# Routed experts: slot numbering inside the shared 128-row expert tiles, with a descending number row for every second expert rank

A Trainium2 kernel in raw Bass, reviewed for correctness before it was run.

## The reference

~~~python
import jax, jax.numpy as jnp
from jax import lax
import numpy as np
D_MODEL = 1024
BATCH = 1
SEQ = 128
DEPTH = 1
DEC_BATCH = 1
DEC_SEQ = 256
PAST_LEN = 128
GRID_W = 64
D_CONV = 512
CONV_W = 3
N_GLA_HEADS = 4
HEAD_DK = 128
HEAD_DV = 128
D_GLA_K = N_GLA_HEADS * HEAD_DK
D_GLA_V = N_GLA_HEADS * HEAD_DV
GLA_RANK = 16
GLA_GATE_NORM = 16.0
GLA_CHUNK = 64
N_EXPERTS = 64
TOP_K = 8
D_EXPERT = 256
D_SHARED = 256
ROUTED_SCALE = 2.5
EPS = 1e-6
SPLIT_SIZES = (D_CONV, D_CONV, D_CONV, D_GLA_K, D_GLA_K, D_GLA_V, D_GLA_V, GLA_RANK, GLA_RANK, D_MODEL, D_MODEL)
D_IN_PROJ = sum(SPLIT_SIZES)
kernel_name = "hybrid_diffusion_conv_gla_moe_step"
def rmsnorm(x, w):
    x32 = x.astype(jnp.float32)
    y = x32 * lax.rsqrt(jnp.mean(x32 * x32, axis=-1, keepdims=True) + EPS)
    return y.astype(x.dtype) * w
def conv3_rows(u, conv_w, conv_b, rows, row_len):
    bsz, l, ch = u.shape
    r = u.reshape(bsz, rows, row_len, ch)
    p = jnp.pad(r, ((0, 0), (0, 0), (1, 1), (0, 0)))
    y = (conv_w[0] * p[:, :, 0:row_len] + conv_w[1] * p[:, :, 1:row_len + 1]
         + conv_w[2] * p[:, :, 2:row_len + 2] + conv_b)
    return y.reshape(bsz, l, ch)
def gla_chunked(q, k, v, log_a, s0):
    bsz, nh, l, dk = q.shape
    dv = v.shape[-1]
    c = GLA_CHUNK
    n = l // c
    f32 = jnp.float32
    q = q.astype(f32).reshape(bsz, nh, n, c, dk)
    k = k.astype(f32).reshape(bsz, nh, n, c, dk)
    v = v.astype(f32).reshape(bsz, nh, n, c, dv)
    bcum = jnp.cumsum(log_a.astype(f32).reshape(bsz, nh, n, c, dk), axis=3)
    mask = jnp.tril(jnp.ones((c, c), dtype=bool))
    diff = bcum[:, :, :, :, None, :] - bcum[:, :, :, None, :, :]
    decay = jnp.exp(jnp.where(mask[:, :, None], diff, -jnp.inf))
    scores = jnp.sum(q[:, :, :, :, None, :] * k[:, :, :, None, :, :] * decay, axis=-1)
    o_intra = jnp.einsum('bhnij,bhnje->bhnie', scores, v)
    b_last = bcum[:, :, :, -1, :]
    k_tail = k * jnp.exp(b_last[:, :, :, None, :] - bcum)
    u = jnp.einsum('bhncd,bhnce->bhnde', k_tail, v)
    a_chunk = jnp.exp(b_last)
    def step(s, inp):
        a, uu = inp
        return a[..., None] * s + uu, s
    s_final, s_starts = lax.scan(step, s0.astype(f32),
                                 (jnp.moveaxis(a_chunk, 2, 0), jnp.moveaxis(u, 2, 0)))
    s_starts = jnp.moveaxis(s_starts, 0, 2)
    o_inter = jnp.einsum('bhncd,bhnde->bhnce', q * jnp.exp(bcum), s_starts)
    o = (o_intra + o_inter).reshape(bsz, nh, l, dv)
    return o, s_final
def to_heads(t, hd):
    bsz, l, _ = t.shape
    return t.reshape(bsz, l, N_GLA_HEADS, hd).transpose(0, 2, 1, 3)
def gla_mixer(q, k, v, g_out, lr_f, lr_b, w_decay, b_decay, gla_norm_w, s0_f, s0_b):
    bsz, l, _ = q.shape
    qh = to_heads(q, HEAD_DK) * (HEAD_DK ** -0.5)
    kh = to_heads(k, HEAD_DK)
    vh = to_heads(v, HEAD_DV)
    la_f = to_heads(jax.nn.log_sigmoid((lr_f @ w_decay[0] + b_decay[0]).astype(jnp.float32)) / GLA_GATE_NORM, HEAD_DK)
    la_b = to_heads(jax.nn.log_sigmoid((lr_b @ w_decay[1] + b_decay[1]).astype(jnp.float32)) / GLA_GATE_NORM, HEAD_DK)
    o_f, s_f = gla_chunked(qh, kh, vh, la_f, s0_f)
    flip = lambda t: jnp.flip(t, axis=2)
    o_b, s_b = gla_chunked(flip(qh), flip(kh), flip(vh), flip(la_b), s0_b)
    o = o_f + flip(o_b)
    o = o * lax.rsqrt(jnp.mean(o * o, axis=-1, keepdims=True) + EPS)
    o = o.astype(q.dtype) * gla_norm_w[None, :, None, :]
    o = o.transpose(0, 2, 1, 3).reshape(bsz, l, D_GLA_V)
    return o * jax.nn.silu(g_out), s_f.astype(q.dtype), s_b.astype(q.dtype)
def moe(h, w_router, b_router, w_gate_e, w_up_e, w_down_e, w_gate_s, w_up_s, w_down_s):
    bsz, l, d = h.shape
    t = h.reshape(bsz * l, d)
    scores = jax.nn.sigmoid((t @ w_router).astype(jnp.float32))
    _, idx = lax.top_k(scores + b_router.astype(jnp.float32), TOP_K)
    sel = jnp.take_along_axis(scores, idx, axis=-1)
    wts = sel / jnp.sum(sel, axis=-1, keepdims=True) * ROUTED_SCALE
    combine = jnp.sum(jax.nn.one_hot(idx, N_EXPERTS, dtype=jnp.float32) * wts[..., None], axis=1)
    hg = jnp.einsum('td,edf->tef', t, w_gate_e)
    hu = jnp.einsum('td,edf->tef', t, w_up_e)
    act = jax.nn.silu(hg) * hu * combine[..., None].astype(t.dtype)
    routed = jnp.einsum('tef,efd->td', act, w_down_e)
    shared = (jax.nn.silu(t @ w_gate_s) * (t @ w_up_s)) @ w_down_s
    return (routed + shared).reshape(bsz, l, d)
def trunk_layer(x, cond, rows, row_len, s0_f, s0_b, p):
    (w_mod, b_mod, norm1_w, w_in, conv_w, conv_b, w_decay, b_decay, gla_norm_w,
     w_br_conv, w_br_gla, w_out, norm2_w, w_router, b_router,
     w_gate_e, w_up_e, w_down_e, w_gate_s, w_up_s, w_down_s) = p
    mod = (jax.nn.silu(cond) @ w_mod + b_mod)[:, None, :]
    sh1, sc1, g1, sh2, sc2, g2 = jnp.split(mod, 6, axis=-1)
    h = rmsnorm(x, norm1_w) * (1 + sc1) + sh1
    points = np.cumsum(SPLIT_SIZES)[:-1].tolist()
    (u_in, gate_b, gate_c, q, k, v, g_out, lr_f, lr_b,
     gate_br_conv, gate_br_gla) = jnp.split(h @ w_in, points, axis=-1)
    y_conv = gate_b * conv3_rows(gate_c * u_in, conv_w, conv_b, rows, row_len)
    y_gla, s_f, s_b = gla_mixer(q, k, v, g_out, lr_f, lr_b, w_decay, b_decay, gla_norm_w, s0_f, s0_b)
    merged = (jax.nn.sigmoid(gate_br_conv) * (y_conv @ w_br_conv)
              + jax.nn.sigmoid(gate_br_gla) * (y_gla @ w_br_gla))
    x = x + g1 * (merged @ w_out)
    h2 = rmsnorm(x, norm2_w) * (1 + sc2) + sh2
    x = x + g2 * moe(h2, w_router, b_router, w_gate_e, w_up_e, w_down_e, w_gate_s, w_up_s, w_down_s)
    return x, s_f, s_b
def setup_inputs(seed: int = 0) -> dict:
    key = jax.random.key(seed)
    ks = jax.random.split(key, 32)
    nrm = lambda i, shape, s: jax.random.normal(ks[i], shape, jnp.float32) * s
    L = DEPTH
    return {
        "x_prompt": nrm(0, (BATCH, SEQ, D_MODEL), 1.0),
        "x_sample": nrm(1, (DEC_BATCH, DEC_SEQ, D_MODEL), 1.0),
        "state_gla": nrm(2, (DEC_BATCH, DEPTH, 2, N_GLA_HEADS, HEAD_DK, HEAD_DV), 0.5),
        "c": nrm(3, (DEC_BATCH, D_MODEL), 1.0),
        "c_ctx": nrm(4, (D_MODEL,), 1.0),
        "w_mod": nrm(5, (L, D_MODEL, 6 * D_MODEL), 0.5 * D_MODEL ** -0.5),
        "b_mod": nrm(6, (L, 6 * D_MODEL), 0.02),
        "norm1_w": 1.0 + nrm(7, (L, D_MODEL), 0.02),
        "w_in": nrm(8, (L, D_MODEL, D_IN_PROJ), D_MODEL ** -0.5),
        "conv_w": nrm(9, (L, CONV_W, D_CONV), CONV_W ** -0.5),
        "conv_b": nrm(10, (L, D_CONV), 0.02),
        "w_decay": nrm(11, (L, 2, GLA_RANK, D_GLA_K), GLA_RANK ** -0.5),
        "b_decay": nrm(12, (L, 2, D_GLA_K), 0.1),
        "gla_norm_w": 1.0 + nrm(13, (L, N_GLA_HEADS, HEAD_DV), 0.02),
        "w_br_conv": nrm(14, (L, D_CONV, D_MODEL), D_CONV ** -0.5),
        "w_br_gla": nrm(15, (L, D_GLA_V, D_MODEL), D_GLA_V ** -0.5),
        "w_out": nrm(16, (L, D_MODEL, D_MODEL), D_MODEL ** -0.5),
        "norm2_w": 1.0 + nrm(17, (L, D_MODEL), 0.02),
        "w_router": nrm(18, (L, D_MODEL, N_EXPERTS), D_MODEL ** -0.5),
        "b_router": nrm(19, (L, N_EXPERTS), 0.01),
        "w_gate_e": nrm(20, (L, N_EXPERTS, D_MODEL, D_EXPERT), D_MODEL ** -0.5),
        "w_up_e": nrm(21, (L, N_EXPERTS, D_MODEL, D_EXPERT), D_MODEL ** -0.5),
        "w_down_e": nrm(22, (L, N_EXPERTS, D_EXPERT, D_MODEL), D_EXPERT ** -0.5),
        "w_gate_s": nrm(23, (L, D_MODEL, D_SHARED), D_MODEL ** -0.5),
        "w_up_s": nrm(24, (L, D_MODEL, D_SHARED), D_MODEL ** -0.5),
        "w_down_s": nrm(25, (L, D_SHARED, D_MODEL), D_SHARED ** -0.5),
        "final_norm_w": 1.0 + nrm(26, (D_MODEL,), 0.02),
    }
def reference(x_prompt, x_sample, state_gla, c, c_ctx, w_mod, b_mod, norm1_w, w_in, conv_w, conv_b,
              w_decay, b_decay, gla_norm_w, w_br_conv, w_br_gla, w_out, norm2_w, w_router, b_router,
              w_gate_e, w_up_e, w_down_e, w_gate_s, w_up_s, w_down_s, final_norm_w):
    y_p = x_prompt
    y_s = x_sample
    ctx_len = x_prompt.shape[1]
    rows = x_sample.shape[1] // GRID_W
    s_zero = jnp.zeros((x_prompt.shape[0], N_GLA_HEADS, HEAD_DK, HEAD_DV), x_prompt.dtype)
    ctx_cond = c_ctx[None, :]
    new_states = []
    for l in range(DEPTH):
        p = (w_mod[l], b_mod[l], norm1_w[l], w_in[l], conv_w[l], conv_b[l], w_decay[l], b_decay[l],
             gla_norm_w[l], w_br_conv[l], w_br_gla[l], w_out[l], norm2_w[l], w_router[l], b_router[l],
             w_gate_e[l], w_up_e[l], w_down_e[l], w_gate_s[l], w_up_s[l], w_down_s[l])
        y_p, s_f, s_b = trunk_layer(y_p, ctx_cond, 1, ctx_len, s_zero, s_zero, p)
        new_states.append(jnp.stack([s_f, s_b], axis=1))
        y_s, _, _ = trunk_layer(y_s, c, rows, GRID_W, state_gla[:, l, 0], state_gla[:, l, 1], p)
    new_state_gla = jnp.stack(new_states, axis=1)
    y_prompt = rmsnorm(y_p, final_norm_w)
    y_sample = rmsnorm(y_s, final_norm_w)
    return (y_prompt, y_sample, new_state_gla)
_drawn_inputs = setup_inputs
def setup_inputs(seed=0):
    import zlib
    import numpy as np
    out = dict(_drawn_inputs(seed))
    spreads = {}
    factors = {'state_gla': 7.984,
     'conv_b': 21.588,
     'gla_norm_w': 17.115,
     'final_norm_w': 21.423,
     'norm2_w': 4.194}
    for name, (base, spread) in spreads.items():
        noise = np.random.default_rng([zlib.crc32(name.encode()), seed]).standard_normal(out[name].shape)
        drawn = base * np.exp(spread * noise) if base else spread * noise
        out[name] = __import__('jax').numpy.asarray(drawn.astype(out[name].dtype))
    for name, factor in factors.items():
        out[name] = (out[name] * factor).astype(out[name].dtype)
    return out
~~~

## The kernel before

This version passed the check below.

Parts that the change does not touch are left out, as marked.

~~~python
from contextlib import ExitStack
import concourse.bass as bass
from concourse import mybir
F32 = mybir.dt.float32
BF16 = mybir.dt.bfloat16
I32 = mybir.dt.int32
U8 = mybir.dt.uint8
ALU = mybir.AluOpType
ACT = mybir.ActivationFunctionType
AX = mybir.AxisListType
P = 128
D = 1024
KT = D // P
CTX = 128
LAT = 256
TOK = CTX + LAT
NT = TOK // P
SEQ_OF = [0, 1, 1]
ROWS = 128
GRID = 64
DC = 512
CT = DC // P
NH = 4
CHUNK = 64
NCH = TOK // CHUNK
RANK = 16
GATE_NORM = 16.0
NE = 64
TOPK = 8
DE = 256
ROUTED_SCALE = 2.5
EPS = 1e-6
CLAMP = 80.0 * GATE_NORM
C_U, C_GB, C_GC, C_Q, C_K, C_V, C_GO, C_LR = (512 * i for i in range(8))
C_GBC = C_LR + 2 * RANK
C_GBG = C_GBC + D
UNITS = 5
UNIT = 2048
NXS = 6
FAR = 8192.0
BIG, MIDDLE = 8, 24
def plan_quads():
# ... lines 43 to 46 left out
    n = len(big) + len(pairs)
    return [big.pop(0) if -(-i * BIG // n) < -(-(i + 1) * BIG // n) else pairs.pop(0) for i in range(n)]
QUADS = plan_quads()
NQ = len(QUADS)
NARROW = NE - (MIDDLE - BIG)
SCAN = {0: [0, 1, 2, 3, 4, 5], 1: [1, 0, 5, 4, 3, 2]}
LAST = {0: CHUNK - 1, 1: 0}
MID = {0: CHUNK // 2 - 1, 1: CHUNK // 2}
# ... lines 55 to 69 left out
ROW_JOBS = [(name, s, i, r + 32 * i, part) for pair in ((("bg1", 0, 1), ("bb", 64, 1)), (("ba", 0, 2), ("bg2", 64, 2)))
# ... lines 71 to 102 left out
def program(nc, x_prompt, x_sample, state_gla, c, c_ctx, w_mod, b_mod, norm1_w, w_in, conv_w, conv_b,
# ... lines 104 to 113 left out
    for n, j in enumerate(jobs):
        bank_of[j] = n % 6 if n < early else (n - early) % 8 if n < late else late_bank[n - late]
        turn_of[j] = taken[bank_of[j]]
        taken[bank_of[j]] += 1
    h2_dram = nc.dram_tensor("h2_rows", [TOK, D], F32).ap()
    rows_dram = nc.dram_tensor("expert_rows", [TOK * TOPK, D], F32).ap()
    with ExitStack() as ctx:
        def sem(name):
            return ctx.enter_context(nc.semaphore(name))
        SIZE = 53200
        arena = ctx.enter_context(nc.sbuf_tensor("arena", [P, SIZE], F32))
        banks = [ctx.enter_context(nc.psum_tensor(f"bank{i}", [P, 512], F32)) for i in range(8)]
# ... lines 126 to 196 left out
        a_h2 = take(3072)
        qry_f = at(a_h2, 2, NH, TOK)
        norm2_rows = at(a_h2, 512)
        h2 = at(a_h2, NT, D)
        y_shared = h2
        a_x = take(4096)
        xn = at(a_x, NT, D)
        states = at(a_x, 2 * NH, 4, P)
        g2_rows = at(take(2048), 2, D)
        def score_tile(n):
            return at(a_x + 3 * NE * n, NT, NE)
        scores, biased, rest, chosen, rank = (score_tile(n) for n in range(5))
        top8 = at(a_x + 3 * NE * 5, NT, 8)
        weight_sum = at(a_x + 3 * NE * 5 + 24, NT)
        key_row = at(a_x + 3584, NE)
        key_col = at(a_x + 3648, 1)
        rank_col = at(a_x + 3649, 1)
        above = at(a_x + 3712, NE)
        below = at(a_x + 3776, NE)
        perm = at(a_x + 3840, NE)
        act_h = at(a_x + 2048, NT, DE)
        actT_h = at(a_x + 2048 + 768, NT, DE)
        x_g = [at(a, D) for a in (a_x, a_x + D)]
        y_e = [at(a, D) for a in (a_x + 2 * D, a_x + 3 * D)]
        a_rows = take(1536)
        mod_rows = at(a_rows, 3, 512)
        vals = at(a_rows, NT, NE, 4)
        onehot = at(a_rows + 768, 2, NT, ROWS)
        a_z = take(512)
        wr = at(a_z, KT, NE)
        restart = at(take(TOK), TOK)
        mask = [arena[:, a:a + TOK // 4].bitcast(U8) for a in (take(TOK // 4), take(TOK // 4))]
        sel = at(take(2 * P), 2, P)
        rows_in = at(take(P), P)
        eye32 = at(take(32), 32)
        modT = at(take(96), 4, 4, 2)
        cols = at(take(44), 44)
        scale1 = at(take(16), KT, 2)
        scond = at(take(16), 2, KT)
        total = at(take(24), 24)
        a_last = at(take(48), 2, 24)
        router_b = at(take(NE), NE)
        x_T = at(a_z, KT, P)
        act_e = at(a_z + 1024, DE)
        actT_e = at(a_z + 1280, DE)
        qv = at(a_z + 1536, 2, 2, NT, 4)
        order_i = at(a_z + 1584, NE).bitcast(I32)
        wt = at(a_z + 1648, 4)
        rows_i = at(a_z + 1652, 4, 2).bitcast(I32)
        count_row = at(a_z + 1664, NE)
        room = at(a_z + 1728, NE)
        assert a_z + 1792 <= top[0]
        iota_i = at(take(P), P).bitcast(I32)
        iota1 = iota_i.bitcast(F32)
        part_i = at(take(1), 1).bitcast(I32)
        part_f = at(take(1), 1)
        far = at(take(2), 2)
        most_f = at(take(1), 1)
        most_i = at(take(1), 1).bitcast(I32)
        tok_far = at(take(2 * NT), 2, NT)
        before = arena[:, take(64):top[0]].bitcast(BF16)
        ones_b = arena[:, take(64):top[0]].bitcast(BF16)
        chosen_b = arena[:, take(96):top[0]].bitcast(BF16).rearrange("p (t e) -> p t e", t=NT)
        ident = at(take(P), P)
        ones = at(take(P), P)
        stat = at(take(16), 16)
        stat2 = at(take(16), 16)
        sem_names = ("cond_in cond_zeroed lr_spread shared_in chosen_ready perm_ready order_ready vals_ready tokens_ready moe_done norm_w_in rows_in routed_ready final_sq final_sqrt final_ready mean_ready low_summed ssil_ready state_done out_done zeroed scale_ready norm2_in small_in x_in state_in wd_in lr_in mod_b_in router_in x_again_in "
                     "act_chain dve_chain pool_chain mod_unit_used "
                     "consts cond_ready sumsq xn_ready mod_ready rstd_ready "
# ... lines 267 to 269 left out
        S = {n: sem(n) for n in sem_names}
# ... lines 271 to 296 left out
        def unit_source(u):
            if u[0] == "mod":
                return w_mod0[:, u[1] * 2048:(u[1] + 1) * 2048].rearrange("(p k) n -> k p n", k=KT)[u[2]]
            if u[0] in ("wbc", "wbg"):
                w = (w_br_conv if u[0] == "wbc" else w_br_gla)[0]
                return w[:, u[1] * 512:(u[1] + 1) * 512].rearrange("(k p) n -> p k n", p=P)
            if u[0] == "wo":
# ... lines 304 to 315 left out
        low_rows_in = [sem(f"low_rows_in{t}") for t in range(NT)]
        high_rows_in = [sem(f"high_rows_in{t}") for t in range(NT)]
        ex_names = ("picked onehot_done tab_done rows_ready rows_seen xtr_done xT_a xT_b gu_done sil_done act_done "
                    "actp_done actT_done y_done y_a y_b").split()
        X = []
        for n in range(2):
            d = {k: sem(f"{k}_{n}") for k in ex_names}
            for k, m in (("w_gu", NXS), ("w_dn", NXS), ("gathered", 2), ("scattered", 2)):
                d[k] = [sem(f"{k}{i}_{n}") for i in range(m)]
            X.append(d)
        spill_ready = sem("spill_ready")
        experts = [(i, rank) for i, quad in enumerate(QUADS) for rank, off, width in quad]
        slot_of = {rank: j % NXS for j, (i, rank) in enumerate(experts)}
        turn_at = {rank: j // NXS + 1 for j, (i, rank) in enumerate(experts)}
        def tiles(quad):
            if len(quad) == 1:
                return [(0, 128, quad[0][0])]
            step = 64 if quad[0][2] == 64 else 32
            return [(off + d, step, rank) for rank, off, width in quad for d in range(0, width, step)]
        def load_expert(eng, x, e, u):
            for n, w in enumerate((w_gate_e, w_up_e)):
                eng.dma_start(expert_w[:, u, UNIT * n:UNIT * n + UNIT],
                              w[0, bass.ds(e, 1)].rearrange("a (p k) f -> p (a k f)", p=P)).then_inc(x["w_gu"][u], 16)
            eng.dma_start(expert_w[:, u, 2 * UNIT:3 * UNIT],
                          w_down_e[0, bass.ds(e, 1)].rearrange("a (p k) n -> p (a k n)", p=P)).then_inc(x["w_dn"][u], 16)
        def spill(eng, body):
            eng.wait_ge(S["tokens_ready"], 1)
            most = eng.value_load(most_i[0:1, 0:1], min_val=0, max_val=TOK)
            for c in range(TOK // ROWS):
                with eng.If(most > ROWS * c):
                    body(eng, X[1], c)
        def pick(pool, b, s, e):
            return pool.tensor_copy(qv[:, b, s], vals[:, :, bass.ds(e, 1), :].rearrange("p t e v -> p t (e v)"))
        def mark(dve, b, s, off, width):
            return dve.tensor_tensor(onehot[:, b, :, off:off + width],
                                     iota1[:, 0:width].unsqueeze(1).to_broadcast([P, NT, width]),
                                     qv[:, b, s, :, 0:1].to_broadcast([P, NT, width]), ALU.is_equal)
        def table(pe, b, s, off, width):
            for t in range(NT):
                ins = pe.matmul(banks[7][off:off + width, 0:4], onehot[:, b, t, off:off + width], qv[:, b, s, t, :],
                                start=(t == 0), stop=(t == NT - 1))
            return ins
        def row_numbers(dve, b):
            dve.tensor_tensor(rows_i[:, b, :], banks[7][:, 1:3], far, ALU.add)
            return dve.tensor_copy(wt[:, b:b + 1], banks[7][:, 3:4])
        bound = {}
        def gather_rows(pool, x, g, b):
            pool.sem_inc(x["rows_seen"], 1)
            pool.indirect_dma_start(out=x_g[b], out_offset=None, in_=h2_dram,
                                    in_offset=bass.IndirectOffsetOnAxis(ap=rows_i[:, g, 0:1], axis=0),
                                    bounds_check=bound["gather"], oob_is_err=False).then_inc(x["gathered"][b], 16)
        def scatter_rows(pool, x, g, b):
            pool.sem_inc(x["rows_seen"], 1)
            pool.indirect_dma_start(out=rows_dram,
                                    out_offset=bass.IndirectOffsetOnAxis(ap=rows_i[:, g, 1:2], axis=0),
                                    in_=y_e[b], in_offset=None,
                                    bounds_check=bound["scatter"], oob_is_err=False).then_inc(x["scattered"][b], 16)
        def rows_to_features(pe, b):
            for k in range(KT):
                ins = pe.transpose(banks[k // 4][:, P * (k % 4):P * (k % 4) + P], x_g[b][:, P * k:P * k + P], ident)
            return ins
        def features_a(dve):
            return dve.tensor_copy(x_T[:, 0:4, :], banks[0].rearrange("p (k s) -> p k s", s=P))
        def features_b(act):
            return act.activation(x_T[:, 4:8, :], banks[1].rearrange("p (k s) -> p k s", s=P), ACT.Copy)
        def gate_up(pe, bank, parts):
            for k in range(KT):
                for off, width, u in parts:
                    w = expert_w[:, u, 0:2 * UNIT].rearrange("p (m k f) -> p m k f", m=2, f=DE)
                    ins = pe.matmul(bank[off:off + width, :], x_T[:, k, off:off + width], w[:, :, k, :],
                                    start=(k == 0), stop=(k == KT - 1))
            return ins
# ... lines 388 to 400 left out
        def down(pe, parts):
            for k in range(2):
                for i in range(2):
                    for off, width, u in parts:
                        w = expert_w[:, u, 2 * UNIT:3 * UNIT].rearrange("p (k n) -> p k n", k=2)
                        ins = pe.matmul(banks[5 + i][off:off + width, :], actT_e[:, P * k + off:P * k + off + width],
                                        w[:, k, 512 * i:512 * i + 512], start=(k == 0), stop=(k == 1))
            return ins
# ... lines 409 to 412 left out
        def sp_experts(sp, x):
            sp.wait_ge(S["order_ready"], 1)
            for j, (i, rank) in enumerate(experts):
                e = sp.value_load(order_i[0:1, rank:rank + 1], min_val=0, max_val=NE - 1)
                if j == 4:
                    full(sp, ("sy", NT - 1, 1))
# ... lines 419 to 421 left out
        def pool_experts(pool, link):
# ... lines 423 to 427 left out
            def prepare(i):
                if i >= 2:
                    pool.wait_ge(x["tab_done"], i - 1)
                for s, (rank, off, width) in enumerate(QUADS[i]):
                    e = pool.value_load(order_i[0:1, rank:rank + 1], min_val=0, max_val=NE - 1)
                    ins = pick(pool, i % 2, s, e)
                ins.then_inc(x["picked"], 1)
# ... lines 435 to 461 left out
        def pe_experts(pe, x):
            def look_up(i):
# ... lines 464 to 466 left out
                if i:
                    pe.wait_ge(x["rows_ready"], i)
                for s, (rank, off, width) in enumerate(QUADS[i]):
                    ins = table(pe, i % 2, s, off, width)
                ins.then_inc(x["tab_done"], 1)
            def transpose_x(i):
# ... lines 473 to 481 left out
        def pe_loop(pe, x, look_up, transpose_x):
            for i, quad in enumerate(QUADS):
                parts = [(off, width, slot_of[rank]) for off, width, rank in tiles(quad)]
                for rank, off, width in quad:
                    pe.wait_ge(x["w_gu"][slot_of[rank]], 32 * turn_at[rank])
                pe.wait_ge(x["xT_a"], i + 1)
                pe.wait_ge(x["xT_b"], i + 1)
# ... lines 489 to 497 left out
                if i + 1 < NQ:
                    transpose_x(i + 1)
                for rank, off, width in quad:
                    pe.wait_ge(x["w_dn"][slot_of[rank]], 16 * turn_at[rank])
                pe.wait_ge(x["actT_done"], i + 1)
                if i:
                    pe.wait_ge(x["y_a"], i)
                    pe.wait_ge(x["y_b"], i)
                down(pe, parts).then_inc(x["y_done"], 1)
        def act_x_half(act, x, i):
            act.wait_ge(x["xtr_done"], i + 1)
            if i:
                act.wait_ge(x["gu_done"], i)
            features_b(act).then_inc(x["xT_b"], 1)
        def act_experts(act, x):
            for i in range(NQ):
                act.wait_ge(x["gu_done"], i + 1)
                if i:
                    act.wait_ge(x["actp_done"], i)
                silu(act, banks[2 + i % 2]).then_inc(x["sil_done"], 1)
                act.wait_ge(x["actp_done"], i + 1)
                if i:
                    act.wait_ge(x["y_done"], i)
                act_features(act).then_inc(x["actT_done"], 1)
                if i + 1 < NQ:
                    act_x_half(act, x, i + 1)
                act.wait_ge(x["y_done"], i + 1)
                act.wait_ge(x["rows_ready"], i + 1)
                if i >= 2:
                    act.wait_ge(x["scattered"][i % 2], 16 * (i // 2))
                weighted_b(act, i % 2, i % 4).then_inc(x["y_b"], 1)
        def dve_experts(dve, x):
            def one_hot(i):
                dve.wait_ge(x["picked"], i + 1)
                if i >= 2:
                    dve.wait_ge(x["tab_done"], i - 1)
                for s, (rank, off, width) in enumerate(QUADS[i]):
                    ins = mark(dve, i % 2, s, off, width)
                ins.then_inc(x["onehot_done"], 1)
            def numbers(i):
                dve.wait_ge(x["tab_done"], i + 1)
                if i >= 4:
                    dve.wait_ge(x["scattered"][i % 2], 16 * (i // 2 - 1))
                row_numbers(dve, i % 4).then_inc(x["rows_ready"], 1)
            def x_half(i):
                dve.wait_ge(x["xtr_done"], i + 1)
                if i:
                    dve.wait_ge(x["gu_done"], i)
                features_a(dve).then_inc(x["xT_a"], 1)
            return one_hot, numbers, x_half
        def dve_loop(dve, x, link, one_hot, numbers, x_half):
            for i in range(NQ):
                if i + 2 < NQ:
                    one_hot(i + 2)
                dve.wait_ge(x["sil_done"], i + 1)
                silu_product(dve, banks[2 + i % 2]).then_inc(x["act_done"], 1)
                if i + 2 < NQ:
                    numbers(i + 2)
                if i + 1 < NQ:
                    x_half(i + 1)
                dve.wait_ge(x["y_done"], i + 1)
                if i >= 2:
                    dve.wait_ge(x["scattered"][i % 2], 16 * (i // 2))
                weighted_a(dve, i % 2, i % 4).then_inc(x["y_a"], 1)
                if i in (4, 5, 6):
                    link(dve.tensor_tensor(y_shared[:, i - 4, :], y_shared[:, i - 4, :], g2_rows[:, SEQ_OF[i - 4], :], ALU.mult))
                    link(dve.tensor_tensor(x1[:, i - 4, :], x1[:, i - 4, :], y_shared[:, i - 4, :], ALU.add))
        def sp_spill(sp, x, c):
            if c == 0:
                sp.wait_ge(spill_ready, 1)
            with sp.Fori(0, NE) as e:
# ... lines 569 to 615 left out
        def dve_spill(dve, x, c):
            if c == 0:
                dve.wait_ge(spill_ready, 1)
                ins = dve.tensor_tensor(vals[:, :, :, 0], vals[:, :, :, 0],
                                        room.unsqueeze(1).to_broadcast([P, NT, NE]), ALU.subtract)
            else:
                dve.wait_ge(x["y_a"], NE * c)
                ins = dve.tensor_scalar(vals[:, :, :, 0], vals[:, :, :, 0], -float(ROWS), None, ALU.add)
            ins.then_inc(x["onehot_done"], 1)
            with dve.Fori(0, NE) as e:
                n = e + NE * c
                dve.wait_ge(x["picked"], n + 1)
                mark(dve, 0, 0, 0, ROWS).then_inc(x["onehot_done"], 1)
                dve.wait_ge(x["tab_done"], n + 1)
                row_numbers(dve, 0).then_inc(x["rows_ready"], 1)
# ... lines 631 to 636 left out
        def vector_part_a(dve, link):
# ... lines 638 to 653 left out
            link(dve.tensor_copy(part_f, part_i))
            link(dve.tensor_copy(iota1, iota_i))
            link(dve.memset(far[:, 0:1], FAR))
            link(dve.memset(far[:, 1:2], TOPK * FAR))
            for t in range(NT):
                dve.tensor_scalar(tok_far[:, 0, t:t + 1], part_f, float(P * t) - FAR, None, ALU.add)
                link(dve.tensor_scalar(tok_far[:, 1, t:t + 1], part_f, float(P * t) - FAR, float(TOPK), ALU.add, ALU.mult))
            link(dve.tensor_reduce(eye32, ident.rearrange("p (q r) -> p r q", r=32), AX.X, ALU.add))
            for s in range(2):
                link(dve.tensor_scalar(sel[:, s, :], ones, eye32[:, s:s + 1], None, ALU.mult))
            dve.wait_ge(S["mod_b_in"], 16 * 8)
            def mod_bias(g):
                job = ("mod", g)
                full(dve, job)
                if g == 0:
                    ins = dve.tensor_tensor(mod_rows[:, 0, :], bank(job)[:, :], mod_rows[:, 0, :], ALU.add)
                else:
                    for q in range(4):
                        r = slice(32 * q, 32 * q + 2)
# ... lines 673 to 689 left out
            link(dve.scalar_tensor_tensor(out=scale1, in0=modT[:, 2:4].rearrange("p q b s -> p (q b) s"), scalar=1.0,
                                          in1=cols[:, 0:8].unsqueeze(2).to_broadcast([P, KT, 2]),
                                          op0=ALU.add, op1=ALU.mult))
            dve.sem_inc(S["scale_ready"], 1)
# ... lines 694 to 722 left out
            link(dve.tensor_tensor(chunks(cum, 1), chunks(zz, 1),
                                   total.unsqueeze(2).to_broadcast([P, 24, CHUNK]), ALU.add))
            for d in range(2):
                b = chunks(cum, d)
                last = b[:, :, LAST[d]:LAST[d] + 1].to_broadcast([P, 24, CHUNK])
                mid = b[:, :, MID[d]:MID[d] + 1].to_broadcast([P, 24, CHUNK])
                dve.tensor_copy(a_last[:, d, :], b[:, :, LAST[d]])
                dve.tensor_tensor(chunks(tail_f, d), last, b, ALU.subtract)
                dve.tensor_tensor(chunks(key_f, d), mid, b, ALU.subtract)
                link(dve.tensor_tensor(chunks(qry_f, d), b, mid, ALU.subtract))
                link(dve.tensor_scalar(key_f[:, d], key_f[:, d], CLAMP, None, ALU.min))
                link(dve.tensor_scalar(qry_f[:, d], qry_f[:, d], CLAMP, None, ALU.min))
                dve.sem_inc(S["last_ready"], 1)
            def rows_of(a):
                return (a[:, 0:CTX], a[:, CTX + 2:].rearrange("p (r t) -> p r t", t=GRID + 2)[:, :, 0:GRID])
            for n in range(CT):
                job = ("gc", n)
                full(dve, job)
                drained(dve, ("u", n))
                line = gated_u[:, n, :]
                dve.tensor_tensor(line[:, 1:CTX + 1], bank(job)[:, 0:CTX], u_sb[:, n, 0:CTX], ALU.mult)
                lat = line[:, CTX + 2:].rearrange("p (r t) -> p r t", t=GRID + 2)[:, :, 1:GRID + 1]
                ins = dve.tensor_tensor(lat, bank(job)[:, CTX:TOK].rearrange("p (r t) -> p r t", t=GRID),
                                        u_sb[:, n, CTX:TOK].rearrange("p (r t) -> p r t", t=GRID), ALU.mult)
                free(ins, job)
                drained(dve, job)
            for n in range(CT):
                line = gated_u[:, n, :]
                w = conv_rows - 2
                link(dve.tensor_scalar(conv_acc[:, 0:w], line[:, 1:w + 1], cols[:, 20 + n:21 + n], cols[:, 28 + n:29 + n],
                                       ALU.mult, ALU.add))
                for tap, off in ((0, 0), (2, 2)):
                    link(dve.scalar_tensor_tensor(out=conv_acc[:, 0:w], in0=line[:, off:off + w],
                                                  scalar=cols[:, 16 + 4 * tap + n:17 + 4 * tap + n],
                                                  in1=conv_acc[:, 0:w], op0=ALU.mult, op1=ALU.add))
                drained(dve, ("gb", n))
                ctx_row, lat_rows = rows_of(conv_acc)
                dve.tensor_tensor(y_conv[:, n, 0:CTX], ctx_row, gb_sb[:, n, 0:CTX], ALU.mult)
                link(dve.tensor_tensor(y_conv[:, n, CTX:TOK].rearrange("p (r t) -> p r t", t=GRID), lat_rows,
                                       gb_sb[:, n, CTX:TOK].rearrange("p (r t) -> p r t", t=GRID), ALU.mult))
            dve.sem_inc(S["conv_done"], 1)
            mod_bias(1)
            for d in range(2):
                for n, f in enumerate((tail_f, key_f, qry_f, cum)):
                    dve.wait_ge(S["exp_ready"], 4 * d + n + 1)
                    src, job = (kT, ("k", NH - 1)) if n < 2 else (qT, ("q", NH - 1))
                    drained(dve, job)
                    dve.tensor_tensor(f[:, d], f[:, d], src, ALU.mult).then_inc(S["fac_ready"], 1)
            mod_bias(2)
            dve.wait_ge(S["state_in"], 16)
            def norms(h):
                job = ("ss", h)
                full(dve, job)
                ins = dve.tensor_scalar(rms_o[:, h, :], bank(job)[:, 0:TOK], 1.0 / P, EPS, ALU.mult, ALU.add)
                free(ins, job)
                drained(dve, job)
            for h in range(NH):
                for d in range(2):
                    job = ("sc", d, h)
                    full(dve, job)
                    if h >= 2:
                        full(dve, ("o", h - 2))
                    free(dve.copy_predicated(masked[:, h % 2, d, :], mask[d], bank(job)[:, 0:TOK]), job)
                for d in range(2):
                    scan, w = SCAN[d], 4 * d + h
                    up = [bank(("up", d, h, ch % 2))[:, P * (ch // 2):P * (ch // 2) + P] for ch in scan]
                    decay = [a_last[:, d, NCH * h + ch:NCH * h + ch + 1] for ch in scan]
                    for i in range(2):
                        full(dve, ("up", d, h, i))
                    link(dve.tensor_copy(states[:, w, 0, :], up[0]))
                    def step(out, old, n):
                        return dve.scalar_tensor_tensor(out=out, in0=old, scalar=decay[n], in1=up[n],
                                                        op0=ALU.mult, op1=ALU.add)
                    link(step(new_st[:, w, :], states[:, w, 0, :], 1))
                    link(step(states[:, w, 1, :], state0[:, w, :], 2))
# ... lines 798 to 891 left out
        def vector_part_b(dve, link):
# ... lines 893 to 895 left out
            full(dve, ("cnt",))
            link(dve.scalar_tensor_tensor(out=key_row[0:NE, :], in0=bank(("cnt",))[0:NE, 0:NE], scalar=float(NE),
                                          in1=iota1[0:NE, 0:NE], op0=ALU.mult, op1=ALU.subtract))
            link(dve.scalar_tensor_tensor(out=key_col[0:NE, :], in0=bank(("cnt",))[0:NE, NE:NE + 1], scalar=float(NE),
                                          in1=part_f[0:NE, :], op0=ALU.mult, op1=ALU.subtract))
            link(dve.tensor_scalar(key_col[0:NE, :], key_col[0:NE, :], -1.0, None, ALU.add))
            link(dve.tensor_scalar(above[0:NE, :], key_row[0:NE, :], key_col[0:NE, 0:1], None, ALU.is_gt))
            link(dve.tensor_reduce(rank_col[0:NE, :], above[0:NE, :], AX.X, ALU.add))
            link(dve.tensor_scalar(perm[0:NE, :], iota1[0:NE, 0:NE], -1.0, rank_col[0:NE, 0:1], ALU.add, ALU.is_equal))
            dve.sem_inc(S["perm_ready"], 1)
            link(dve.tensor_scalar(below[0:NE, :], key_row[0:NE, :], key_col[0:NE, 0:1], None, ALU.is_lt))
# ... lines 907 to 919 left out
            for t in range(NT):
                ins = dve.tensor_tensor_scan(rank[:, t, :], ones[:, 0:NE], chosen[:, t, :], 0.0, ALU.mult, ALU.add)
            link(ins)
            link(dve.tensor_tensor(rank, rank, chosen, ALU.subtract))
            for t in range(NT):
                dve.tensor_scalar(vals[:, t, :, 1], ones[:, 0:NE], tok_far[:, 0, t:t + 1], None, ALU.mult)
                dve.tensor_scalar(vals[:, t, :, 2], rank[:, t, :], tok_far[:, 1, t:t + 1], None, ALU.add)
            link(dve.scalar_tensor_tensor(out=vals[:, :, :, 3], in0=scores, scalar=ROUTED_SCALE,
                                          in1=weight_sum.unsqueeze(2).to_broadcast([P, NT, NE]),
                                          op0=ALU.mult, op1=ALU.mult))
            dve.sem_inc(S["vals_ready"], 1)
            one_hot, numbers, x_half = dve_experts(dve, X[0])
            def shared_product(t):
                job = ("sgu", t)
# ... lines 934 to 941 left out
            shared_product(1)
            numbers(0)
            numbers(1)
            shared_product(2)
            dve.sem_inc(S["ssil_ready"], NT)
            job = ("ranks",)
            full(dve, job)
            link(dve.tensor_scalar(room, bank(job)[:, 0:NE], float(NARROW), 32.0, ALU.is_lt, ALU.mult))
            link(dve.tensor_tensor(count_row, count_row, room, ALU.subtract))
            for edge in (MIDDLE, BIG):
                ins = dve.tensor_scalar(above, bank(job)[:, 0:NE], float(edge), 32.0, ALU.is_lt, ALU.mult)
                if edge == BIG:
                    free(ins, job)
                    drained(dve, job)
                else:
                    link(ins)
                link(dve.tensor_tensor(room, room, above, ALU.add))
# ... lines 959 to 969 left out
            for job in jobs[-6:]:
                drained(dve, job)
            dve_loop(dve, X[0], link, one_hot, numbers, x_half)
            spill(dve, dve_spill)
            def joined(t):
# ... lines 975 to 1000 left out
        def _(sp):
            sp.dma_start(scond[:, 0, :], c_ctx.rearrange("(p k) -> p k", k=KT)).then_inc(S["cond_in"], 16)
            sp.dma_start(scond[:, 1, :], c.rearrange("b (p k) -> (b p) k", k=KT)).then_inc(S["cond_in"], 16)
            for n, u in enumerate(units):
                if n >= UNITS:
                    old = units[n - UNITS]
                    if old[0] == "mod" and old[2] < KT - 1:
                        sp.wait_ge(S["mod_unit_used"], (KT - 1) * old[1] + old[2] + 1)
                    else:
                        full(sp, last_job(old))
                sp.dma_start(unit_view(u), unit_source(u)).then_inc(unit_in[n % UNITS], 16)
# ... lines 1012 to 1028 left out
            for t in range(NT):
                sp.wait_ge(S["final_ready"], t + 1)
                dst = y_prompt[0] if t == 0 else y_sample[0, P * (t - 1):P * t, :]
                sp.dma_start(dst, x1[:, t, :]).then_inc(S["out_done"], 16)
            sp.wait_ge(S["out_done"], 16 * 4)
        @block.gpsimd
        def _(pool):
# ... lines 1036 to 1047 left out
            for d in range(2):
                link(pool.memset(mask[d], 0))
                m = mask[d].rearrange("p (t b i) -> p t b i", t=NT, b=2)
                for b in range(2):
                    link(pool.memset(m[64 * b:64 * b + 64, :, b, :], 1))
                    sign = 1 if d == 0 else -1
                    link(pool.affine_select(out=m[64 * b:64 * b + 64, :, b, :].bitcast(mybir.dt.int8),
                                            in_=m[64 * b:64 * b + 64, :, b, :].bitcast(mybir.dt.int8),
# ... lines 1056 to 1070 left out
        def _(act):
# ... lines 1072 to 1084 left out
            for r, src, n in loads:
                act.dma_start(rows_in[r:r + n, :], src.rearrange("(r q) -> r q", q=P)).then_inc(S["small_in"], 16)
            act.dma_start(rows_in[16:28, :], conv_w[0].rearrange("w (r q) -> (w r) q", q=P)).then_inc(S["small_in"], 16)
            act.dma_start(rows_in[32:36, :], gla_norm_w[0]).then_inc(S["small_in"], 16)
            act.dma_start(rows_in[36:44, :], b_decay[0].rearrange("w (r q) -> (w r) q", q=P)).then_inc(S["small_in"], 16)
            act.dma_start(lrw[:, :, 0, :], w_in0[:, C_LR:C_LR + 2 * RANK].rearrange("(k p) n -> p k n", p=P)).then_inc(S["lr_in"], 16)
            act.wait_ge(S["zeroed"], 1)
# ... lines 1092 to 1109 left out
            act.dma_start(state0, state_gla[0, 0].rearrange("w h k v -> k (w h) v")).then_inc(S["state_in"], 16)
            act.dma_start(router_b, b_router.to_broadcast([P, NE])).then_inc(S["router_in"], 16)
            act.dma_start(wr, w_router[0].rearrange("(p k) n -> p k n", p=P)).then_inc(S["router_in"], 16)
            act.wait_ge(S["scale_ready"], 1)
# ... lines 1114 to 1138 left out
            act.wait_ge(S["conv_done"], 1)
            for name, dst, scale in (("k", kT, 1.0), ("q", qT, float(P) ** -0.5)):
                for n in range(CT):
                    full(act, (name, n))
# ... lines 1143 to 1218 left out
            act_experts(act, X[0])
            act.dma_start(last_w, final_norm_w.unsqueeze(0).to_broadcast([P, D])).then_inc(S["norm_w_in"], 16)
            spill(act, act_spill)
            act.activation(stat2[:, 15:16], ones[:, 0:1], ACT.Sqrt)
# ... lines 1223 to 1229 left out
        def _(pe):
# ... lines 1231 to 1240 left out
            def modulation(u):
                job, k = ("mod", u[1]), u[2]
                ps = bank(job) if k else start(job)
                arrived(u)
                for q in range(4):
                    m, cond = (2, scond[:, :, k]) if u[1] else (32, cond_cols[:, k, :])
                    ins = pe.matmul(ps[32 * q:32 * q + m, :], cond, unit_view(u)[:, 512 * q:512 * q + 512],
                                    start=(k == 0), stop=(k == KT - 1), skip_group_check=True)
                if k == KT - 1:
                    finish(ins, job)
                else:
                    ins.then_inc(S["mod_unit_used"], 1)
            def project(name, ncols):
# ... lines 1254 to 1286 left out
            pe.wait_ge(S["small_in"], 16 * 6)
            finish(pe.transpose(ps[:, 0:44], rows_in[0:44, :], ident[0:44, 0:44]), job)
            for k in range(4, KT):
                transpose_in(k)
# ... lines 1291 to 1337 left out
            for h in range(NH):
# ... lines 1339 to 1358 left out
                for d in range(2):
                    drained(pe, ("sc", d, h))
                    for t in range(NT):
                        pe.matmul(ps[:, P * t:P * t + P], v_sb[:, t, P * h:P * h + P],
                                  masked[:, h % 2, d, P * t:P * t + P],
                                  start=(d == 0 and t == 0), stop=False, skip_group_check=True)
                for d in range(2):
                    for i in range(2):
# ... lines 1367 to 1371 left out
                    for n, (ch, st) in enumerate(starts):
                        ins = pe.matmul(ps[:, CHUNK * ch:CHUNK * ch + CHUNK], st,
                                        cum[:, d, h, CHUNK * ch:CHUNK * ch + CHUNK],
                                        start=False, stop=(d == 1 and n == 4), skip_group_check=True)
                finish(ins, job)
                if h:
# ... lines 1378 to 1508 left out
_INS = ["x_prompt", "x_sample", "state_gla", "c", "c_ctx", "w_mod", "b_mod", "norm1_w", "w_in", "conv_w", "conv_b",
        "w_decay", "b_decay", "gla_norm_w", "w_br_conv", "w_br_gla", "w_out", "norm2_w", "w_router", "b_router",
        "w_gate_e", "w_up_e", "w_down_e", "w_gate_s", "w_up_s", "w_down_s", "final_norm_w"]
_OUTS = [((1, CTX, D), "float32"), ((1, LAT, D), "float32"), ((1, 1, 2, NH, P, P), "float32")]
def kernel(**inputs):
# ... lines 1514 to 1519 left out
    for name in _INS:
        a = _np.ascontiguousarray(inputs[name])
        arrays[f"in_{name}_dram"] = a
        args.append(nc.dram_tensor(f"in_{name}_dram", a.shape, _mybir.dt.from_np(a.dtype), kind="ExternalInput").ap())
    for i, (shape, dtype) in enumerate(_OUTS):
        dt = _mybir.dt.from_np(_np.dtype(dtype))
        args.append(nc.dram_tensor(f"out_{i}_dram", shape, dt, kind="ExternalOutput").ap())
# ... lines 1527 to 1530 left out
~~~

## The change

The change makes experts of odd rank fill their slot of the 128-row tile from the far end, while even ranks still fill from the front. A second number row, `downward`, holds 128 down to 1. It is computed once on the Vector engine from `iota1`, in the SBUF columns of the start-up staging tile `rows_in`. `mark` takes the last `width` entries of that row when `falling` is set, so the one-hot matrix still covers queue positions 1 to `width`. The overflow pass keeps the ascending row.

~~~diff
--- before.py
+++ after.py
@@ -226,9 +226,11 @@
         wr = at(a_z, KT, NE)
         restart = at(take(TOK), TOK)
         mask = [arena[:, a:a + TOK // 4].bitcast(U8) for a in (take(TOK // 4), take(TOK // 4))]
         sel = at(take(2 * P), 2, P)
-        rows_in = at(take(P), P)
+        a_rows_in = take(P)
+        rows_in = at(a_rows_in, P)
+        downward = at(a_rows_in, P)
         eye32 = at(take(32), 32)
         modT = at(take(96), 4, 4, 2)
         cols = at(take(44), 44)
         scale1 = at(take(16), KT, 2)
@@ -345,11 +347,12 @@
                 with eng.If(most > ROWS * c):
                     body(eng, X[1], c)
         def pick(pool, b, s, e):
             return pool.tensor_copy(qv[:, b, s], vals[:, :, bass.ds(e, 1), :].rearrange("p t e v -> p t (e v)"))
-        def mark(dve, b, s, off, width):
+        def mark(dve, b, s, off, width, falling=False):
+            numbers = downward[:, P - width:P] if falling else iota1[:, 0:width]
             return dve.tensor_tensor(onehot[:, b, :, off:off + width],
-                                     iota1[:, 0:width].unsqueeze(1).to_broadcast([P, NT, width]),
+                                     numbers.unsqueeze(1).to_broadcast([P, NT, width]),
                                      qv[:, b, s, :, 0:1].to_broadcast([P, NT, width]), ALU.is_equal)
         def table(pe, b, s, off, width):
             for t in range(NT):
                 ins = pe.matmul(banks[7][off:off + width, 0:4], onehot[:, b, t, off:off + width], qv[:, b, s, t, :],
@@ -531,9 +534,9 @@
                 dve.wait_ge(x["picked"], i + 1)
                 if i >= 2:
                     dve.wait_ge(x["tab_done"], i - 1)
                 for s, (rank, off, width) in enumerate(QUADS[i]):
-                    ins = mark(dve, i % 2, s, off, width)
+                    ins = mark(dve, i % 2, s, off, width, rank % 2 == 1)
                 ins.then_inc(x["onehot_done"], 1)
             def numbers(i):
                 dve.wait_ge(x["tab_done"], i + 1)
                 if i >= 4:
@@ -760,8 +763,9 @@
                 dve.tensor_tensor(y_conv[:, n, 0:CTX], ctx_row, gb_sb[:, n, 0:CTX], ALU.mult)
                 link(dve.tensor_tensor(y_conv[:, n, CTX:TOK].rearrange("p (r t) -> p r t", t=GRID), lat_rows,
                                        gb_sb[:, n, CTX:TOK].rearrange("p (r t) -> p r t", t=GRID), ALU.mult))
             dve.sem_inc(S["conv_done"], 1)
+            link(dve.tensor_scalar(downward, iota1, -1.0, float(P + 1), ALU.mult, ALU.add))
             mod_bias(1)
             for d in range(2):
                 for n, f in enumerate((tail_f, key_f, qry_f, cum)):
                     dve.wait_ge(S["exp_ready"], 4 * d + n + 1)
~~~

## The check

The check is the build for the chip, then a run in the instruction-level simulator with its race detector on. The run must end, and the outputs must be finite and agree with the reference within bounds. The ways it can end:

A. it passes
B. a data race: two accesses to the same memory (SBUF, PSUM or DRAM) that nothing orders, a PSUM bank conflict among them
C. a semaphore race: a wait that different increments can meet, or an increment or clear that is not ordered with a wait and can change what the wait sees
D. deadlock or hang: instructions wait on each other for ever, whether the build finds the cycle, the simulator stops, or the run times out
E. NaN or inf turns up in an output or on the way
F. wrong values: finite, but they differ from the reference by more than the check allows
G. a read of memory that was never written or still holds another tile's data, or an access out of bounds
H. the build refuses the kernel: no space, an operand or instruction that the hardware rules do not allow, or a check of the builder such as low-precision accumulation
I. the chip stops the program with an error

## The review, before the run

**Reuse of the `rows_in` columns (highest risk).** `a_rows_in = take(P)` is the same allocation at the same point, so no other address moves.
- The old writers are the ACT-queue DMAs counted by `small_in`. The visible reader is `pe.transpose(ps[:, 0:44], rows_in[0:44, :], ident[0:44, 0:44])`, behind `pe.wait_ge(S["small_in"], 16 * 6)`.
- That wait asks for the full count: three shown DMAs (conv_w, gla_norm_w, b_decay) plus the `loads` loop. Row ranges 16–28, 32–36 and 36–44 leave 0–16 and 28–32 for the loop.
- The new writer is DVE, after `conv_done`. By then DVE has read `cols`, the product of that transpose, for `scale1`, and again for the conv taps (`cols[:, 20 + n:21 + n]`). The chain DMA, PE wait, transpose, `cols`, DVE is therefore closed before the write, whichever engine evacuated the transpose.
- No shown code loads or reads `rows_in` later. The semaphore `S["rows_in"]` only shares the name. `downward` therefore survives to the last `one_hot`.

**Write then read of `downward`.** Both sides are DVE. The Trainium skill's "VectorE: DVE Perf Modes" says program order alone does not make a same-engine read-after-write safe. Here the write is wrapped in `link(...)`, the kernel's chaining helper. Many more linked instructions come before `one_hot(0)`. The instruction writes all 128 partitions, so the rows of `rows_in` above 44, never loaded, are not read unwritten.

**Values.** `perm` compares `iota1 - 1` with a zero-based rank, so `iota1` is 1..128.
- Column j of `downward` is 129 − (j+1) = 128 − j.
- The slice `[P - width:P]` starts at `width` and ends at 1. Width 32 gives columns 96..127, values 32..1. Width 96 gives columns 32..127, values 96..1. Width 128 gives the whole row.
- Zero never appears, just as in the ascending row. All values are exact in fp32.

**Agreement with the overflow pass.** The main pass still takes positions 1..width of each expert, and `dve_spill` subtracts `room` and marks the rest with the default `falling=False`. No token is lost or doubled.

**Consumers of row order.** `table` builds token number, destination row and weight for each row from the same one-hot, so all three move together. `gate_up` and `down` cover every row of each part from `tiles(quad)`. `rows_dram` is addressed by token and choice, so the position in the tile is irrelevant. Each row's matmul sum is unchanged.

**Empty rows.** An unmatched row gets 0 + 8192 for the gather and 65536 for the scatter, beyond the 384-row and 3072-row tensors, so both skip it. For odd ranks the gap now leads the slot. Gaps in mid-tile already existed wherever a second expert followed a partly filled first. Stale `x_g` rows hold zeros, and later gathered rows. Weight 0 and the skipped scatter keep them out of the result.

**Semaphores and engines.**
- `one_hot` keeps its `picked` and `tab_done` waits and its single `onehot_done` increment per quad. No loop count changes.
- The only extra increment comes from one more `link`.
- `mark` keeps its shapes, and both operands still start at partition 0.
- PSUM use, including the quadrant-aligned groups in bank 7, is untouched.

**Names and build.** `numbers` inside `mark` is local and does not collide with the closure of that name. `rank` in `one_hot` is the Python integer from `QUADS`, not the score tile. The two-operation `tensor_scalar` form is already used for `tok_far`.

The place that deserves the least trust is the lifetime of `rows_in`, because some code is not shown. The visible dependence through `cols` covers it.

A 92%, B 3%, C 0.5%, D 0.5%, E 1%, F 2%, G 0.5%, H 0.4%, I 0.1%

Forecast: A

## The result

The version produced NaN or inf.

~~~text
NonfiniteError: expert_rows has 235520 nan elements, 44.921875%
~~~

## The repair

A later version passed the same check. Against the failing version:

~~~diff
--- before.py
+++ after.py
@@ -221,21 +221,19 @@
         a_rows = take(1536)
         mod_rows = at(a_rows, 3, 512)
         vals = at(a_rows, NT, NE, 4)
         onehot = at(a_rows + 768, 2, NT, ROWS)
         a_z = take(512)
         wr = at(a_z, KT, NE)
         restart = at(take(TOK), TOK)
         mask = [arena[:, a:a + TOK // 4].bitcast(U8) for a in (take(TOK // 4), take(TOK // 4))]
         sel = at(take(2 * P), 2, P)
-        a_rows_in = take(P)
-        rows_in = at(a_rows_in, P)
-        downward = at(a_rows_in, P)
+        rows_in = at(take(P), P)
         eye32 = at(take(32), 32)
         modT = at(take(96), 4, 4, 2)
         cols = at(take(44), 44)
         scale1 = at(take(16), KT, 2)
         scond = at(take(16), 2, KT)
         total = at(take(24), 24)
         a_last = at(take(48), 2, 24)
         router_b = at(take(NE), NE)
         x_T = at(a_z, KT, P)
@@ -250,20 +248,22 @@
         assert a_z + 1792 <= top[0]
         iota_i = at(take(P), P).bitcast(I32)
         iota1 = iota_i.bitcast(F32)
         part_i = at(take(1), 1).bitcast(I32)
         part_f = at(take(1), 1)
         far = at(take(2), 2)
         most_f = at(take(1), 1)
         most_i = at(take(1), 1).bitcast(I32)
         tok_far = at(take(2 * NT), 2, NT)
-        before = arena[:, take(64):top[0]].bitcast(BF16)
+        a_before = take(64)
+        before = arena[:, a_before:top[0]].bitcast(BF16)
         ones_b = arena[:, take(64):top[0]].bitcast(BF16)
+        downward = at(a_before, P)
         chosen_b = arena[:, take(96):top[0]].bitcast(BF16).rearrange("p (t e) -> p t e", t=NT)
         ident = at(take(P), P)
         ones = at(take(P), P)
         stat = at(take(16), 16)
         stat2 = at(take(16), 16)
         sem_names = ("cond_in cond_zeroed lr_spread shared_in chosen_ready perm_ready order_ready vals_ready tokens_ready moe_done norm_w_in rows_in routed_ready final_sq final_sqrt final_ready mean_ready low_summed ssil_ready state_done out_done zeroed scale_ready norm2_in small_in x_in state_in wd_in lr_in mod_b_in router_in x_again_in "
                      "act_chain dve_chain pool_chain mod_unit_used "
                      "consts cond_ready sumsq xn_ready mod_ready rstd_ready "
                      "abs_ready log_ready cum_ready last_ready exp_ready fac_ready conv_done "
@@ -758,19 +758,18 @@
                     link(dve.scalar_tensor_tensor(out=conv_acc[:, 0:w], in0=line[:, off:off + w],
                                                   scalar=cols[:, 16 + 4 * tap + n:17 + 4 * tap + n],
                                                   in1=conv_acc[:, 0:w], op0=ALU.mult, op1=ALU.add))
                 drained(dve, ("gb", n))
                 ctx_row, lat_rows = rows_of(conv_acc)
                 dve.tensor_tensor(y_conv[:, n, 0:CTX], ctx_row, gb_sb[:, n, 0:CTX], ALU.mult)
                 link(dve.tensor_tensor(y_conv[:, n, CTX:TOK].rearrange("p (r t) -> p r t", t=GRID), lat_rows,
                                        gb_sb[:, n, CTX:TOK].rearrange("p (r t) -> p r t", t=GRID), ALU.mult))
             dve.sem_inc(S["conv_done"], 1)
-            link(dve.tensor_scalar(downward, iota1, -1.0, float(P + 1), ALU.mult, ALU.add))
             mod_bias(1)
             for d in range(2):
                 for n, f in enumerate((tail_f, key_f, qry_f, cum)):
                     dve.wait_ge(S["exp_ready"], 4 * d + n + 1)
                     src, job = (kT, ("k", NH - 1)) if n < 2 else (qT, ("q", NH - 1))
                     drained(dve, job)
                     dve.tensor_tensor(f[:, d], f[:, d], src, ALU.mult).then_inc(S["fac_ready"], 1)
             mod_bias(2)
             dve.wait_ge(S["state_in"], 16)
@@ -915,18 +914,19 @@
             free(dve.scalar_tensor_tensor(out=vals[:, :, :, 0],
                                           in0=bank(job)[:, 0:NT * NE].rearrange("p (t e) -> p t e", t=NT), scalar=1.0,
                                           in1=chosen, op0=ALU.add, op1=ALU.mult), job)
             job = ("order",)
             full(dve, job)
             ins = dve.tensor_copy(order_i[0:1, :], bank(job)[0:1, 0:NE])
             free(ins, job)
             drained(dve, job)
             dve.sem_inc(S["order_ready"], 1)
+            link(dve.tensor_scalar(downward, iota1, -1.0, float(P + 1), ALU.mult, ALU.add))
             for t in range(NT):
                 ins = dve.tensor_tensor_scan(rank[:, t, :], ones[:, 0:NE], chosen[:, t, :], 0.0, ALU.mult, ALU.add)
             link(ins)
             link(dve.tensor_tensor(rank, rank, chosen, ALU.subtract))
             for t in range(NT):
                 dve.tensor_scalar(vals[:, t, :, 1], ones[:, 0:NE], tok_far[:, 0, t:t + 1], None, ALU.mult)
                 dve.tensor_scalar(vals[:, t, :, 2], rank[:, t, :], tok_far[:, 1, t:t + 1], None, ALU.add)
             link(dve.scalar_tensor_tensor(out=vals[:, :, :, 3], in0=scores, scalar=ROUTED_SCALE,
                                           in1=weight_sum.unsqueeze(2).to_broadcast([P, NT, NE]),
~~~

## Which parts matter

Each of these was run through the same check:

- only the part of the repair at lines 259 to 261 (from `before = arena[:, take(64):top[0]].bitcast(BF16)`) of the failing version: produced NaN or inf, as before
- only the part of the repair at lines 767 to 767 (from `link(dve.tensor_scalar(downward, iota1, -1.0, float(P + 1), ALU.mult, `) of the failing version: read memory that it had not written, or went out of bounds ("RuntimeError: Attempt to read data for sbuf tensor arena (id: 6) accessed memory that's partially uninitialized")
- only the part of the repair at lines 924 to 924 (from `for t in range(NT):`) of the failing version: produced NaN or inf, as before
- the repair without its part at lines 230 to 232 (from `a_rows_in = take(P)`) of the failing version: passed the check
- the repair without its part at lines 767 to 767 (from `link(dve.tensor_scalar(downward, iota1, -1.0, float(P + 1), ALU.mult, `) of the failing version: produced NaN or inf, as before
- the repair without its part at lines 924 to 924 (from `for t in range(NT):`) of the failing version: produced NaN or inf, as before

## Why

**The fault is an address overlap.** `downward` lies in columns that `actT_e` overwrites on every quad.

Counting the `take` calls after `a_z` in the failing version:
- `take(512)` covers `a_z`+0..512.
- `restart` takes 384, up to 896.
- Two masks of `TOK // 4` = 96 reach 1088.
- `sel` takes 256, up to 1344.
- `a_rows_in = take(P)` is therefore `a_z`+1344..1472.

The expert phase lays its own views over the same span. `actT_e = at(a_z + 1280, DE)` is `a_z`+1280..1536, so all 128 columns of `downward` lie inside it, as columns 64..191 of `actT_e`.

**Order of events.** `actT_e` is what `down` reads after `actT_done`, the semaphore that `act_features(act)` raises. The body of `act_features` is left out; that it fills `actT_e` is inferred from this.
- `one_hot(2)` runs at the top of the first trip of `dve_loop`, before `silu_product(...)` raises `act_done`. The first `act_features` waits for `actp_done`, which by its name comes after that. Quads 0 to 2 are thus marked with good numbers.
- At the end of that trip DVE waits for `y_done`, which PE raises only after `actT_done`. So `one_hot(3)`, in the next trip, compares odd-rank queue positions with quad 0's activations. Each later quad is compared with the activations of the quad three before it.

These accesses are chained by semaphores, which fits the absence of a race report.

Activations almost never equal a whole queue position. An odd-rank one-hot row that matches nothing is then zero, `table` yields 0 for it, and `row_numbers` yields 8192 and 65536. The bounds checks skip the gather and the scatter, and those rows of `rows_dram` are never written. The simulator's NaN fill stays there.

**The message.** 235520 / 1024 = 230 rows. 235520 / 0.44921875 = 524288, or 512 rows, which is 128 tokens times four choices. A little under half missing fits even ranks and the first quads being right. That this is one of the reads counted by `low_rows_in` or `high_rows_in` is inferred.

**The repair.** It needs three things together.
- `downward = at(a_before, P)` moves the row onto `before` and `ones_b`, outside the `a_z` overlay.
- Deleting the write after `conv_done` protects those two constants while they are still needed. Without this deletion the repair fails with NaN or inf.
- The write after `order_ready` fills the row once they are finished with. Without it the repair also fails: the row holds the constants' bits.

The late write alone, still in `rows_in`, fails. So the time of the write was not the trouble: the damage comes after `order_ready`. The address alone fails too, because the early write then destroys the constants. Deleting the early write alone gives "partially uninitialized". At least one odd-rank mark thus reads the `rows_in` columns while part of them is still unwritten, which agrees with quads 0 to 2 being marked before the first `act_features`.

The hunk restoring `rows_in = at(take(P), P)` is irrelevant: the repair passes without it, since the later definition of `downward` replaces the first. The repair is a cure, not a silenced check.

**Not settled:** the exact set of 230 rows, and where the NaN first appears in the partial repairs, whose messages are not shown.

## On a chip

It would do harm on a chip: the overlap is in the addresses the code gives, so most odd-rank experts would lose their scatter and the final sum would read stale DRAM in those rows. The values need not be NaN there, so the result could be finite and silently wrong. This rests on the code; no chip run is shown.

## The review in hindsight

The review failed in the step from "No shown code loads or reads `rows_in` later." to the conclusion "`downward` therefore survives to the last `one_hot`." It searched for later uses of the name `rows_in` and took that for the lifetime of the columns. It closed the past side, old DMAs and the transpose before the new write, and looked for later writers by that name alone, not by the columns.

The answer was in printed lines. `x_T = at(a_z, KT, P)`, `actT_e = at(a_z + 1280, DE)` and `assert a_z + 1792 <= top[0]` show an overlay running 1792 columns from an allocation of only 512. Adding 512 + 384 + 192 + 256 puts `rows_in` at `a_z`+1344..1472, inside `actT_e`.

The review did name the lifetime of `rows_in` as the least trusted place, but blamed omitted code and let "The visible dependence through `cols`" settle it. It also described how an unmatched row skips its scatter, without asking what becomes of the destination if a real token is unmatched. It gave E 1%.

## What to carry to other kernels

When a change makes a dead buffer hold something long-lived, compute its address range and compare it with every view laid over the arena by base plus offset; searching for the buffer's name is not enough. Check both directions: the old contents must be finished with before the new write, and no later writer may touch the range before the last read. Semaphores that order an overwrite before a read can leave the reader with well-ordered wrong data, and no race was reported here. Moving such a value onto other constants needs the write moved past their last use too, as the partial repairs showed.
